# A change to a kernel

A Trainium2 kernel in raw Bass. Each change is traced through the code before it is run; then its result is given, and at the end why.

## The inputs

From the reference program:

~~~python
D_MODEL = 2048
BATCH = 1
SEQ = 256
DEPTH = 2
N_EVEN = (DEPTH + 1) // 2
N_ODD = DEPTH // 2
N_MEM = 256
ROPE_THETA = 500000.0
ROT_FRAC = 4
EPS = 1e-6
Q_BLOCK = 128
MLA_HEADS = 8
MLA_Q_RANK = 512
MLA_KV_RANK = 256
MLA_NOPE = 128
MLA_ROPE = 64
MLA_V = 128
MOBA_HEADS = 8
MOBA_DH = 128
MOBA_BLOCK = 256
MOBA_TOPK = 3
MOBA_QCHUNK = 32
SWA_HEADS = 16
SWA_KV_HEADS = 2
SWA_DH = 64
SWA_WINDOW = 128
DIL_HEADS = 6
DIL_DH = 128
DIL_PATTERNS = ((128, 1), (512, 4), (2048, 16))
MEM_HEADS = 4
MEM_DH = 128
MEMQ_W = MEM_HEADS * MEM_DH
EVEN_VW = MLA_HEADS * MLA_V + MOBA_HEADS * MOBA_DH + MEMQ_W
EVEN_SPLITS = (MLA_Q_RANK, MLA_KV_RANK, MLA_ROPE, 3 * MOBA_HEADS * MOBA_DH, MEMQ_W, EVEN_VW)
EVEN_IN = sum(EVEN_SPLITS)
ODD_VW = SWA_HEADS * SWA_DH + DIL_HEADS * DIL_DH + MEMQ_W
ODD_SPLITS = ((SWA_HEADS + 2 * SWA_KV_HEADS) * SWA_DH, 3 * DIL_HEADS * DIL_DH, MEMQ_W, ODD_VW)
ODD_IN = sum(ODD_SPLITS)
GRID_W = 64
CTX_LEN = 256
N_MIXERS = 2
N_LRU = (DEPTH + 1) // 2
def setup_inputs(seed=0):
    out = dict(first_inputs(seed))
    for name, value in second_inputs(seed + 1).items():
        if name != "x":
            out[name + "_2"] = value
    return out
def setup_inputs(seed=0):
    import zlib
    import numpy as np
    out = dict(_drawn_inputs(seed))
    spreads = {}
    factors = {'ev_norm_g': 8.0,
     'ev_q_norm_g': 8.0,
     'ev_kv_norm_g': 8.0,
     'ev_mem_norm_g': 8.0,
     'od_norm_g': 8.0,
     'od_sinks': 33.362,
     'od_mem_norm_g': 8.0,
     'final_norm_g': 2.807,
     'lru_conv_b_2': 3.117,
     'lru_gate_b_2': 25.695,
     'att_q_norm_2': 8.0,
     'att_k_norm_2': 8.0,
     'att_lambda_2': 6.981,
     'att_subln_2': 4.822}
    for name, (base, spread) in spreads.items():
        noise = np.random.default_rng([zlib.crc32(name.encode()), seed]).standard_normal(out[name].shape)
        drawn = base * np.exp(spread * noise) if base else spread * noise
        out[name] = __import__('jax').numpy.asarray(drawn.astype(out[name].dtype))
    for name, factor in factors.items():
        out[name] = (out[name] * factor).astype(out[name].dtype)
    return out
~~~

## The kernel

This version passes the check below. Parts that the changes do not touch are left out, as marked.

~~~python
import math
from contextlib import ExitStack
import numpy as np
import concourse.bass as bass
from concourse import mybir
F32 = mybir.dt.float32
F32R = mybir.dt.float32r
ACT = mybir.ActivationFunctionType
ALU = mybir.AluOpType
AX = mybir.AxisListType.X
P = 128
SEQ = 256
D = 2048
KT = D // P
# ... lines 15 to 17 left out
MLA_HEADS, MLA_QR, MLA_KVR, NOPE, ROPE, MLA_DV = 8, 512, 256, 128, 64, 128
MOBA_HEADS, DH = 8, 128
MEM_HEADS = 4
MEMW = MEM_HEADS * DH
EV_VW = MLA_HEADS * MLA_DV + MOBA_HEADS * DH + MEMW
EV_CKV = MLA_QR
EV_KPE = EV_CKV + MLA_KVR
EV_LAT = EV_KPE + ROPE
EV_QKV = 0
EV_QM = EV_QKV + 3 * MOBA_HEADS * DH
EV_GATE = EV_QM + MEMW
EV_W = EV_GATE + EV_VW
# ... lines 30 to 33 left out
OD_VC = OD_KC + SWA_KV * SWA_DH
# ... lines 35 to 38 left out
OD_GATE = OD_QM + MEMW
OD_VW = SWA_HEADS * SWA_DH + DIL_HEADS * DH + MEMW
OD_IN = OD_GATE + OD_VW
EV_QA = EV_QKV
EV_KVA = EV_QA + MLA_HEADS * (NOPE + ROPE)
# ... lines 44 to 47 left out
CHUNK = 512
SLOTS = 8
HIS = 4
UNIT = 2 * CHUNK
CONSTS = {}
MASKW = P + SEQ
def _lay_consts():
    at = 0
# ... lines 56 to 62 left out
def shape_constants():
    out = np.zeros((P, NCONST), np.float32)
    def put(name, a):
        at, width = CONSTS[name]
# ... lines 67 to 104 left out
    for _name, _, _n in _tile:
# ... lines 106 to 120 left out
EV_Y_B = MLA_HEADS
EV_Y_M = MLA_HEADS + MOBA_HEADS
OD_Y_D = SWA_HEADS * SWA_DH // P
OD_Y_M = OD_Y_D + DIL_HEADS
SC128, SC64 = DH ** -0.5, SWA_DH ** -0.5
MEM_EV = Heads("mem_ev", "plain", EV_QM, 0, MEMW, EV_GATE + EV_Y_M * P, EV_Y_M, None, SC128, mem=0)
MOBA = Heads("moba", "plain", EV_QKV, EV_QKV + 1024, EV_QKV + 2048, EV_GATE + EV_Y_B * P, EV_Y_B, "causal", SC128)
MLA = Heads("mla", "mla", EV_QA, EV_KVA, EV_KVA + NOPE, EV_GATE, 0, "causal", (NOPE + ROPE) ** -0.5)
SWA = [Heads(f"swa{j}", "swa", 512 * j, j, OD_VC + 64 * j, OD_GATE + 512 * j, 4 * j, "swa", SC64, sink=8 * j) for j in range(2)]
# ... lines 130 to 135 stand in the diff
MOD_CHUNK = [(0, m) for m in range(12)] + [(1, m) for m in range(N_HOST, 8)] + [(1, 11)]
MOD_SLOTS = 4
MOD_COLS = 2 * MOD_SLOTS
ROUND_AT = (0, 4, 8, 12, 16, 18, 19)
# ... lines 140 to 154 stand in the diff
        places = [1, 3]
    if pairs and before_head:
        places[-1] = n
    for k in range(n + 1):
# ... lines 159 to 171 stand in the diff
    return turns
def chunk_units(stage, chunks, per=8):
    return [(stage, per * c + j) for c in chunks for j in range(per)]
# ... lines 175 to 198 stand in the diff
for _stage in ("mkv0", "mkv1", "ev_a"):
    _queue(chunk_units(_stage, range(2)))
_queue(EV_FIRST)
_queue(EV_SECOND)
for _turn in EV_TURNS:
    for _gap in _turn.gaps:
        _queue(_gap)
_queue(chunk_units("ukv", range(4), 1))
# ... lines 207 to 222 left out
for _stage, _n in (("od_out", 36), ("lru_in", 64), ("lru_out", 40), ("att_in", 128), ("att_out", 32)):
    for _u in range(_n):
# ... lines 225 to 227 left out
        if _stage == "att_in" and _u >= 32 and _u % 32 in GATE_BEHIND:
            _queue([("gate_mod", _u // 32 * 8 - 8 + _u % 32 // 2)])
POS = {unit: at for at, unit in enumerate(RING)}
assert len(POS) == len(RING)
UNIT0 = {stage: POS[stage, 0] for stage in ("od_out", "lru_in", "lru_out", "att_in", "att_out")}
LO_BY = []
def shared_lo(name, u):
    return name == "lru_out" and u < 2 or u % 2 == 1 and (name == "lru_out" and u >= 32 or name == "att_in" and u < 16)
SPLIT_BEFORE = []
# ... lines 237 to 243 stand in the diff
    LO_BY.append((_pool, _made[_pool]))
    _made[_pool] += 1
SPLIT_UNITS = [U for U, by in enumerate(LO_BY) if by is not None]
AHEAD = 5
MEM_PIECES = ((0, 256), (256, 512), (512, 1024), (1024, 1536), (1536, 2048))
MEM_BEFORE = {0: 0, 1: 1, 2: 2, 4: 3, 6: 4}
def mem_piece(j):
    return next(n for n, (first, end) in enumerate(MEM_PIECES) if first <= 2 * P * j < end)
GATES_AT = 15872
ATT_RING, ATT_SPLIT = 40, 32
GATE_TAKEN = 1
def att_at(i, u):
# ... lines 256 to 262 stand in the diff
def units_of(stage):
    return CHUNK_UNITS.get(stage, 8)
def multiplied(stage, c):
    return max(POS[stage, u] for u in range(c * units_of(stage), (c + 1) * units_of(stage))) + 1
def unit_width(stage, u):
    if stage == "ev_a" and u >= 8:
# ... lines 269 to 274 left out
for _g, _chunk in enumerate(EVICTED):
    if _g < 6:
        BANKS[_chunk] = (2 * (_g % 2), 2 * (_g % 2) + 1)
    elif _chunk == ("od_b", OD_PRE[0]):
        BANKS[_chunk] = (2, 7)
        _turned = 0
    else:
        BANKS[_chunk] = (_turned % 3, (_turned + 1) % 3)
# ... lines 283 to 291 stand in the diff
    g = EVICTED.index((stage, c))
    held = [2 * e + w + 1 for e in range(g) for w in range(2) if BANKS[EVICTED[e]][w] == BANKS[stage, c][m]]
    return max(held) if held else 0
def rows_free(bank, before):
    return max(2 * e + w + 1 for e in range(EVICTED.index(before)) for w in range(2) if BANKS[EVICTED[e]][w] == bank)
def gate_chunk(turn):
    h, i = turn.heads, turn.i
    if h is MEM_OD:
# ... lines 300 to 319 left out
ROUNDS_BEFORE_MLA = sum(POS["mod", round_end(r)] < POS["ukv", 0] for r in range(N_ROUND))
# ... lines 321 to 324 left out
def build(nc, t, consts, out):
    ctx = ExitStack()
    with ctx:
        def sb(name, shape, dtype=F32, owner=ctx):
            return owner.enter_context(nc.sbuf_tensor(name, shape, dtype))
        def sem(name):
            return ctx.enter_context(nc.semaphore(name))
        GROWS = nc.dram_tensor("gate_rows", [3, D], F32).ap()
        PS = ctx.enter_context(nc.psum_tensor("ps", [P, 8, CHUNK], F32))
# ... lines 334 to 336 left out
        CS = sb("cond_t", [P, 2 * KT + 32])
        SEL = sb("row_sums", [P, 1])
        MODT = sb("mod_t", [P, 2, 48, 2])
# ... lines 340 to 342 left out
        SC = sb("scalars", [P, 512])
# ... lines 344 to 347 left out
        with ExitStack() as first:
# ... lines 349 to 356 left out
            HB = sb("proj", [P, 12800], owner=first)
# ... lines 358 to 368 left out
        def raw(U, n=UNIT):
            return RA[:, U % SLOTS, 0:n]
        def high(U, n=UNIT):
            return WH[:, SPLIT_BEFORE[U] % HIS, 0:n]
        def low(U, n=UNIT):
            return WL[:, U % SLOTS, 0:n]
        def const(name):
            at, width = CONSTS[name]
# ... lines 377 to 381 left out
        def at(v, i=None, per=0):
# ... lines 383 to 391 left out
        MKV = MKVB[:].rearrange("p (l t c) -> p l t c", l=2, t=TT)
        HE = HB[:, 0:TT * EV_W].rearrange("p (t c) -> p t c", c=EV_W)
        HO = HB[:, 0:TT * OD_IN].rearrange("p (t c) -> p t c", c=OD_IN)
        MEMX = MEMB[:].rearrange("p (t d) -> p t d", t=TT)
        GR = GRB[:].rearrange("p (v c) -> p v c", c=P)
        HQ = AR[:, 0:TT * EV_LAT].rearrange("p (t c) -> p t c", c=EV_LAT)
# ... lines 398 to 410 left out
        MODS_EV, MODS_OD = HB[:, TT * EV_W:TT * EV_W + CHUNK], a_qrt
# ... lines 412 to 420 left out
        HSC = l_hs.rearrange("p (d s) -> p d s", d=2)
        LTMP = l_hs
        LA = LAF.rearrange("p (d s) -> p d s", d=2)
        LW = LWF.rearrange("p (d s) -> p d s", d=2)
        LTAB = SC[:, 164:164 + 18 * 12].rearrange("p (k j) -> p k j", j=12)
        BV = SC[:, 380:404].rearrange("p (b j) -> p b j", b=2)
# ... lines 427 to 432 stand in the diff
        G_LAT, G_CTX, G_ATT = BUF[:, 12288:14336], BUF[:, 14336:16384], BUF[:, 0:D]
        TMP_G = G_LAT.rearrange("p (j c) -> p j c", j=4)
        XCH, XCL = GX[:, 0:CHUNK], GX[:, CHUNK:2 * CHUNK]
        GWH = GX[:, 2 * CHUNK:3 * CHUNK].rearrange("p (j d) -> p j d", j=4)
        d_qk, d_v, d_g, d_y, d_qkt, d_e, d_pt, d_os = carve(BUF, 0, (3072, 2048, 1024, 4096, 3072, 2048, 1024, 1024))
# ... lines 438 to 445 left out
        HACC = (BUF[:, 0:2 * CHUNK].rearrange("p (w c) -> p w c", w=2), BUF[:, 6144:6144 + 2 * CHUNK].rearrange("p (w c) -> p w c", w=2))
        GACC = d_y[:, 3 * 1024:3 * 1024 + CHUNK]
# ... lines 448 to 451 left out
        s_mem = [sem(f"mem_landed{q}") for q in range(len(MEM_PIECES))]
        s_warm = sem("warm_operand_zeroed")
        s_first_rows, s_second_rows = sem("first_vector_rows_loaded"), sem("second_vector_rows_loaded")
        s_const, s_consta, s_rows, s_x, s_bc, s_ctx, s_fg, s_cx2, s_out = map(sem, (
            "const_loaded", "first_const_loaded", "vector_rows_loaded", "x_loaded", "bcast_loaded",
            "ctx_loaded", "final_g_loaded", "ctx_loaded_again", "out_stored"))
        s_w = [sem(f"weights_landed{j}") for j in range(SLOTS)]
        s_hi, s_lo, s_lop, s_wused = map(sem, ("weights_hi", "weights_lo_by_vector", "weights_lo_by_gpsimd", "weight_units_used"))
        s_vt, s_vec, s_cond, s_cs, s_cz = map(sem, ("vectors_transposed", "vectors_ready", "cond_hi", "cond_ready", "cond_spaced"))
        s_sq, s_sqc, s_ms, s_rt, s_rs = map(sem, ("squares_summed", "chunk_squares_summed", "mean_square", "root_taken", "rstd_ready"))
        s_xn, s_xt, s_tmp, s_xh, s_xl = map(sem, ("rows_normalized", "rows_transposed", "features_scaled", "features_hi", "features_lo"))
        s_mraw, s_mh, s_ml = map(sem, ("second_mem_features_scaled", "second_mem_features_hi", "second_mem_features_lo"))
        s_gd, s_ge, s_rh, s_re = map(sem, ("chunk_first_tile_done", "chunk_evicted", "residual_gated", "residual_added"))
        s_rope, s_kpe, s_kpt = map(sem, ("rope_done", "kpe_transposed", "kpe_ready"))
        s_kd, s_kdt, s_kts, s_t1, s_qk, s_sc, s_sm, s_mx, s_ex, s_pt, s_pe, s_o, s_rl, s_ys, s_yt, s_yh, s_ye = map(sem, (
            "swa_keys_doubled", "swa_keys_transposed", "swa_keys_ready", "head_qk_transposed", "head_qk_ready", "head_scores",
            "head_masked", "head_max", "head_exp", "head_p_transposed", "head_p_ready", "head_out", "head_recip", "head_y",
            "y_pair_transposed", "y_pair_hi", "y_pair_lo"))
# ... lines 470 to 475 stand in the diff
            "lru_decay_ready", "lru_exp_ready", "lru_table_ready", "x_times_final_g", "rows0_chunk_normalized", "rows1_chunk_normalized"))
        SQUARED = np.cumsum([2, 2, 4, 2, 2]).tolist()
        s_gw = [sem(f"gate_weights_landed{b}") for b in range(2)]
        s_ri = sem("last_gates_taken")
        s_gxh, s_gxl = map(sem, ("gate_operands_hi", "gate_operands_lo"))
        s_cv, s_xc, s_gt, s_sg, s_gs, s_ab, s_w2a, s_w2, s_sqr, s_ix, s_b, s_sn, s_hsum, s_y, s_bv = map(sem, (
            "lru_conv_tap", "lru_conv", "lru_gates", "lru_sigmoids", "lru_silu", "lru_a", "lru_a2", "lru_1ma2", "lru_sqrt",
            "lru_ix", "lru_b", "lru_scan", "lru_sum", "lru_y", "lru_block_vectors"))
        s_yhi, s_ylo = map(sem, ("y_hi", "y_lo"))
        s_gst, s_gbr, s_gcol = map(sem, ("gate_columns_stored", "gate_rows_loaded", "gate_columns_ready"))
        s_dqe, s_dstep, s_tstep, s_pstep, s_dm, s_dp0, s_qn = map(sem, (
            "diff_chunk_evicted", "diff_head_step", "diff_tail_step", "diff_prep_step", "diff_qk_ms", "diff_qk_root", "diff_qk_normal"))
        s_e1, s_e2, s_e3, s_e4, s_e5, s_e8, s_e9, s_e10, s_e11, s_oe = map(sem, (
            "diff_qk_transposed", "diff_qk_ready", "diff_scores", "diff_max", "diff_exp", "diff_weights",
            "diff_w_transposed", "diff_w_ready", "diff_o", "diff_o_ready"))
        s_om, s_or, s_oy, s_dyt, s_dye = map(sem, ("diff_o_ms", "diff_o_root", "diff_y", "diff_y_transposed", "diff_y_ready"))
        s_osq = sem("diff_o_square")
# ... lines 493 to 500 left out
        def landed(U, i=None, per=0):
            return at(16 * (U // SLOTS + 1), i, 16 * per // SLOTS)
        def lo_made(U, i=None, per=0, turns=0):
            pool, before = LO_BY[U]
            per = ATT_SPLIT if per == ATT_RING else per
            return s_lop if pool else s_lo, at(before + 1 - turns * per, i, per)
        def raw_free(U, i=None, per=0, turns=0):
            return s_wused, at(U + 1 - turns * per, i, per)
        @block.sync
        def _(sp):
            sp.dma_start(ident, consts[:, 0:P]).then_inc(s_const, 16)
            def unit(U, w, k0, nk, col, n, i=None, per=0):
                dst = raw(U, nk * n).rearrange("p (k n) -> p k n", k=nk)
# ... lines 514 to 519 stand in the diff
                src = w.rearrange("(k p) n -> p k n", p=P)[:, k0:k0 + nk, bass.ds(cols, n)]
# ... lines 521 to 527 stand in the diff
                    unit(U, t["ev_w_in"][0], 2 * j, 2, EV_CKV * c, EV_LAT - EV_CKV if c else CHUNK)
                elif stage == "od_c":
                    unit(U, t["od_w_in"][0], 2 * j, 2, OD_IN // CHUNK * CHUNK, OD_IN % CHUNK)
                else:
                    name, col = {"mkv0": ("ev_w_mem_kv", 0), "mkv1": ("od_w_mem_kv", 0), "ev_b": ("ev_w_in", EV_LAT), "uq": ("ev_w_uq", 0),
                                 "ukv": ("ev_w_ukv", 0), "ev_out": ("ev_w_out", 0), "od_b": ("od_w_in", 0), "od_out": ("od_w_out", 0)}[stage]
                    unit(U, t[name][0], 2 * j, 2, col + c * CHUNK, CHUNK)
            mem = t["mem"].rearrange("b (t p) d -> p (b t) d", p=P)
            for U, (stage, u) in enumerate(RING[:FIRST_LOOPED]):
                if U in MEM_BEFORE:
                    n = MEM_BEFORE[U]
                    cols = slice(*MEM_PIECES[n])
                    sp.dma_start(MEMX[:, :, cols], mem[:, :, cols]).then_inc(s_mem[n], 16)
                weights(U, stage, u)
                if U == 7:
                    for v, tile in enumerate(VECTORS[1:], 1):
                        row = 0
                        for name, layer, n in tile:
# ... lines 546 to 549 left out
                            sp.dma_start(GR[row:row + n, v, :], src.rearrange("(r c) -> r c", c=P)).then_inc(s_rows, 16)
                            row += n
                if U == 9:
                    sp.dma_start(SUBG, t["att_subln_2"][0].unsqueeze(0).to_broadcast([P, 128])).then_inc(s_bc, 16)
                    sp.dma_start(QG, t["att_q_norm_2"][0].unsqueeze(0).to_broadcast([P, 64])).then_inc(s_bc, 16)
                    sp.dma_start(KG, t["att_k_norm_2"][0].unsqueeze(0).to_broadcast([P, 64])).then_inc(s_bc, 16)
                    sp.dma_start(LV, t["att_lambda_2"][0].rearrange("a b -> (a b)").unsqueeze(0).to_broadcast([P, 256])).then_inc(s_bc, 16)
                    sp.dma_start(SINK, t["od_sinks"][0].unsqueeze(0).to_broadcast([P, 16])).then_inc(s_bc, 16)
                if U in (10, 12):
                    half = slice((U - 10) * CHUNK, (U - 8) * CHUNK)
                    sp.dma_start(X[:, :, half], t["x"].rearrange("b (t p) d -> p (b t) d", p=P)[:, :, half]).then_inc(s_x, 16)
                if U == 14:
                    sp.dma_start(CSTA[:], consts[:, NCONST_ALL:NCONST]).then_inc(s_consta, 16)
                    sp.dma_start(CST[:, P:NCONST_ALL], consts[:, P:NCONST_ALL]).then_inc(s_consta, 16)
            gwv = t["lru_gate_w_2"][0].rearrange("d g n c e -> c d g n e")
            lw = t["lru_w_in_2"][0]
            def lru_units(i):
                loop = i is not None
                for b in range(2):
# ... lines 569 to 573 left out
                    if loop:
                        sp.wait_ge(s_gt, i * 2 + b - 1)
                    else:
                        sp.wait_ge(s_xn, 1)
                    for d in range(2):
                        for g in range(2):
                            sp.dma_start(GW[:, b, d * 2 + g, :], gwv[:, d, g, bass.ds(n, 1), :]).then_inc(s_gw[b], 16)
# ... lines 581 to 584 left out
            sp.wait_ge(s_modd, ROUNDS_OF_EVEN)
# ... lines 586 to 605 left out
            for j, (c, u) in enumerate(OUT_UNITS[:16]):
                if j == 6:
                    sp.wait_ge(s_modd, N_ROUND)
                    sp.wait_ge(s_gcol, GROUPS - 1)
# ... lines 610 to 615 left out
            for c in range(4):
                cols = slice(c * CHUNK, (c + 1) * CHUNK)
                if c < 3:
                    sp.wait_ge(s_re, RES0["att_out"] + c + 1)
                    sp.dma_start(ov[:, :, cols], X[:, :, cols]).then_inc(s_out, 16)
                else:
                    for tt in range(TT):
                        sp.wait_ge(s_re, RES0["att_out"] + 4 + tt)
                        sp.dma_start(ov[:, tt, cols], X[:, tt, cols]).then_inc(s_out, 16)
            sp.wait_ge(s_out, 80)
        @block.tensor
        def _(pe):
            def split_ready(U, i=None, per=0):
                pe.wait_ge(*lo_made(U, i, per))
            def multiply(U, k0, nk, kt, n, tiles, x, i=None, per=0, hold=None, order=None, tile_done=None):
                split_ready(U, i, per)
                stage, g = RING[U - GATE_TAKEN] if U >= GATE_TAKEN else (None, 0)
                if stage == "gate_mod":
                    pe.wait_ge(s_gm, at(2 * g + 2, i, 16))
# ... lines 635 to 645 left out
                mm.then_inc(s_wused, used_by(U))
            def product(stage, c, kt, n, tiles, x, i=None, per=0):
                units = -(-kt // 2)
                for u in range(units):
                    multiply(POS[stage, c * units + u], 2 * u, min(2, kt - 2 * u), kt, n, tiles, x, i, per)
            def xt(k, m):
                cols = slice(k * SEQ + m * P, k * SEQ + (m + 1) * P)
# ... lines 653 to 687 left out
            def tiles_of(rows):
                return lambda tt, k: rows[:, tt, k * P:(k + 1) * P]
            def features_ready(ahead=0):
                pe.wait_ge(s_xl, fills[0] - ahead)
            MB = 3
            def fill_mod(u):
                m, j = divmod(u, 8)
                r = next(n for n in range(N_ROUND) if m in round_chunks(n))
                slot = m - ROUND_AT[r]
# ... lines 697 to 702 stand in the diff
                    mm = pe.matmul(PS[g:g + MOD_COLS, MB, :], CZ[:, first:first + MOD_COLS], raw(U)[:, k % 2 * CHUNK:(k % 2 + 1) * CHUNK],
                                   start=(slot == 0 and k < 4), stop=(m == round_chunks(r)[-1] and k >= KT - 4))
                mm.then_inc(s_wused, 1)
            def sum_mod(r, bank=MB):
                pe.wait_ge(s_mods, r + 1)
                rows = MODS_EV if r < ROUNDS_OF_EVEN else MODS_OD
                for j in range(4):
                    mm = pe.transpose(PS[:, bank, j * P:(j + 1) * P], rows[:, j * P:(j + 1) * P], ident)
                mm.then_inc(s_modt, 1)
            def y_transposes_of(layer, p):
                j = YT_AT[layer, p]
                bank = YT[j][2]
                H, gate = (HE, EV_GATE) if layer == "ev" else (HO, OD_GATE)
# ... lines 716 to 718 left out
                for k in range(2):
                    for tt in range(TT):
                        c = gate + (2 * p + k) * P
                        mm = pe.transpose(PS[:, bank, (k * TT + tt) * P:(k * TT + tt + 1) * P], H[:, tt, c:c + P], ident)
                mm.then_inc(s_yt, 1)
            def fill(units):
                for stage, u in units:
                    if POS[stage, u] in SUMS_BY:
# ... lines 727 to 732 stand in the diff
                        project(stage, u)
            def head_turn(turn):
                h, i, n0 = turn.heads, turn.i, 2 * turn.number
                H = HE if turn.even else HO
                width = {"mla": NOPE + ROPE}.get(h.kind, P)
                kv_width = {"mla": NOPE + MLA_DV}.get(h.kind, P)
# ... lines 739 to 741 left out
                else:
                    pe.wait_ge(s_ge, evicted("ev_b", 6) if turn.even else evicted("od_b", 7))
                if h is MLA:
                    pe.wait_ge(s_ge, evicted("ukv", i))
                for a in range(1 if h.pair else 2):
# ... lines 747 to 749 left out
                    if not h.pair:
                        for tt in range(TT):
                            k = h.k + (2 * i + a) * kv_width
                            rows = H[:, tt, k:k + P] if h.mem is None else MKV[:, h.mem, tt, k:k + P]
# ... lines 754 to 777 left out
                if h is MLA:
                    for tt in range(TT):
                        for a in range(2):
                            n, half = h.s_width(tt), slice(ROPE * a, ROPE * (a + 1))
# ... lines 782 to 801 left out
                for a in range(2):
                    pe.wait_ge(s_pe, n0 + a + 1)
                    v = h.v if h.pair else h.v + (2 * i + a) * kv_width
                    for tt in range(TT):
                        kts = [kt for kt, t_ in h.blocks if t_ == tt]
                        for kt in kts:
                            rows = H[:, kt, v:v + w] if h.mem is None else MKV[:, h.mem, kt, v:v + w]
# ... lines 809 to 815 left out
                if turn is MLA_TURNS[1]:
                    pe.wait_ge(s_ge, evicted("ukv", 3))
                    pe.wait_ge(s_mods, ROUNDS_BEFORE_MLA)
# ... lines 819 to 830 left out
            def mem1(k, m):
                cols = slice(k * SEQ + m * P, k * SEQ + (m + 1) * P)
# ... lines 833 to 899 left out
            def x_added(c):
                return lambda j: pe.wait_ge(s_re, RES0["ev_out"] + c + 1)
# ... lines 902 to 908 left out
            pe.wait_ge(s_re, RES0["ev_out"] + 3)
# ... lines 910 to 919 left out
            pe.wait_ge(s_ge, evicted("od_b", 0))
# ... lines 921 to 953 left out
            def lru_first(part, half, lat):
                U = UNIT0["lru_in"] + part * 2 + half
                split_ready(U)
                if not lat:
                    pe.wait_ge(s_xl, FEATURES_CTX + (4 if half else 8))
# ... lines 959 to 970 left out
                if lat:
                    mm.then_inc(s_wused, 1)
# ... lines 973 to 996 left out
            def lru_products(b, i=None):
                n = lambda plus: at(b + plus, i, 2)
                pe.wait_ge(s_xc, n(1))
                for part in range(2):
                    if part:
                        pe.wait_ge(s_gs, n(1))
                    for half in range(2):
# ... lines 1004 to 1014 left out
                        mm.then_inc(s_wused, 1)
# ... lines 1016 to 1220 left out
        def _(act):
            row = 0
            for name, layer, n in VECTORS[0]:
                act.dma_start(GR[row:row + n, 0, :], t[name][layer].rearrange("(r c) -> r c", c=P)).then_inc(s_second_rows if row else s_first_rows, 16)
# ... lines 1225 to 1274 left out
            def evict(stage, c):
                act.wait_ge(s_gd, EVICTED.index((stage, c)) + 1)
                r, j0, n, silu = {"mkv0": 0, "mkv1": 0, "ev_a": 1, "ev_b": 1, "uq": 2, "ukv": 2, "od_b": 3, "od_c": 3}[stage], 0, CHUNK, False
                cols = slice(c * CHUNK, (c + 1) * CHUNK)
                if stage in ("mkv0", "mkv1"):
                    rows = MKV[:, 0 if stage == "mkv0" else 1]
                elif stage == "ev_a":
                    rows, cols, n = HQ, slice(EV_CKV, EV_LAT) if c else slice(0, MLA_QR), EV_LAT - EV_CKV if c else MLA_QR
                elif stage == "ev_b":
                    rows, silu = HE, c >= EV_GATE // CHUNK
                elif stage == "uq":
                    rows, cols = HE, slice(EV_QA + c * CHUNK, EV_QA + (c + 1) * CHUNK)
                elif stage == "ukv":
                    rows, j0, cols = HE, 2, slice(EV_KVA + c * CHUNK, EV_KVA + (c + 1) * CHUNK)
                elif stage == "od_b":
                    rows, silu = HO, c >= OD_GATE // CHUNK
                else:
                    rows, silu, n, cols = HO, True, OD_IN % CHUNK, slice(OD_IN // CHUNK * CHUNK, OD_IN)
                if stage in ("uq", "od_b"):
                    act.wait_ge(s_rs, r + 1)
                for m in range(TT):
                    if m:
                        act.wait_ge(s_wused, multiplied(stage, c))
# ... lines 1298 to 1365 left out
            for u in range(8, 16):
                hi_to(5 + u)
                if u == 13:
                    act.wait_ge(s_cond, 1)
                    act.wait_ge(s_vec, 5)
                    act.activation(CS[:, 0:2 * KT].rearrange("p (k v) -> p k v", v=2), GT[:, VEC_AT["c_2"]:VEC_AT["c_2"] + 32].rearrange("p (v k) -> p k v", v=2), ACT.Silu).then_inc(s_cs, 1)
                if u == 15:
                    act.wait_ge(s_lam, 1)
                    act.activation(SC[:, 0:32], SC[:, 0:32], ACT.Exp, scale=-1.0)
                    act.activation(SC[:, 64:66], SC[:, 64:66], ACT.Exp).then_inc(s_exl, 1)
# ... lines 1376 to 1477 left out
            def rows1_normalized(c):
                cols = slice(c * CHUNK, (c + 1) * CHUNK)
                act.activation(XN[:, 1, cols], XG[:, 1, cols], ACT.Copy, scale=ST[:, 5, 3:4]).then_inc(s_xn1, 1)
# ... lines 1481 to 1519 left out
            def last_lru_block():
                act.wait_ge(s_wused, UNIT0["lru_out"])
# ... lines 1522 to 1589 left out
            def take_chunk(i, part, dest, tiles, bank, silu=False):
                if isinstance(i, int):
                    act.wait_ge(s_wused, att_at(i - silu, 8 * part + 7) + 1)
                else:
                    act.wait_ge(s_wused, i * ATT_RING + (att_at(i, 8 * part + 7) + 1 - (ATT_RING if silu else 0)))
# ... lines 1595 to 1703 left out
        def _(dve):
# ... lines 1705 to 1709 left out
            def lo(U, n=UNIT, i=None, per=0):
                dve.wait_ge(s_hi, at(SPLIT_BEFORE[U] + 1, i, ATT_SPLIT if per == ATT_RING else per))
# ... lines 1712 to 1731 left out
            def mean_square_of_chunks(r, sums_of, summed):
                dve.wait_ge(s_sqc, summed)
                link(dve.tensor_reduce(ST[:, r, 0:TT], sums_of, AX, ALU.add))
                dve.tensor_scalar(ST[:, r, 0:TT], ST[:, r, 0:TT], 1.0 / D, EPS, ALU.mult, ALU.add).then_inc(s_ms, 1)
# ... lines 1736 to 1750 left out
            def rope(name, x, table, rot, lead, scratch=lambda tt: (ROT_A, ROT_B), dests=None):
                tab = const(table).rearrange("p (t z c) -> p t z c", t=TT, z=2)
                half = rot // 2
                heads = math.prod(lead)
# ... lines 1755 to 1773 left out
            def residual_add(stage, c):
                dve.wait_ge(s_wused, multiplied(stage, c))
                for m in range(TT):
                    x = X[:, m, c * CHUNK:(c + 1) * CHUNK]
                    bank = 4 + m if (stage, c) == ("ev_out", 1) else 2 * (c % 2) + m if stage == "od_out" else ((0, 1), None, (2, 6), (0, 1))[c][m]
                    ins = dve.tensor_tensor(out=x, in0=PS[:, bank, :], in1=x, op=ALU.add)
                ins.then_inc(s_re, 1)
            def mod_rows(r):
                dve.wait_ge(s_wused, POS["mod", round_end(r)] + 1)
# ... lines 1783 to 1790 stand in the diff
                for w in range(2):
                    ins = dve.tensor_reduce(cols[:, :, w].rearrange("p (s b) -> p s b", b=4),
                                            parts[:, :, :, w:2 * n:2].rearrange("p b g s -> p s b g"), AX, ALU.add)
# ... lines 1794 to 1799 stand in the diff
                    half = u // 8 - 4
                    dve.wait_ge(s_ge, evicted("ev_b", 2 + half))
                    rope(f"moba{half}", lambda tt: HE[:, tt, 0:2048].rearrange("p (z h c) -> p z h c", z=2, c=DH)[:, :, 4 * half:4 * half + 4, 0:32],
                         "r32", 32, (2, 4))
                elif (stage, u) == ("ukv", 0):
                    dve.wait_ge(s_ge, evicted("uq", 2))
                    qa = heads(HE, EV_QA, EV_KVA, NOPE + ROPE)
# ... lines 1807 to 1809 left out
                elif (stage, u) == ("od_b", 8 * 8 + 1):
                    dve.wait_ge(s_ge, evicted("od_b", 2))
# ... lines 1812 to 1814 left out
                elif (stage, u) == ("od_b", 8 * 3 + 1):
                    dve.wait_ge(s_ge, evicted("od_b", 1))
                    q1 = heads(HO, 512, 1024, SWA_DH)
                    rope("swa1", lambda tt: q1(tt)[:, :, 0:16], "r16", 16, (8,))
                elif (stage, u) == ("od_b", 8 * 6 + 1):
                    dve.wait_ge(s_ge, evicted("od_b", 5))
                    qd = heads(HO, OD_QD, OD_VD, DH)
                    rope("dil", lambda tt: qd(tt)[:, :, 0:32], "r32", 32, (12,))
            def follow(units):
                for unit in units:
                    U = POS[unit]
# ... lines 1826 to 1831 stand in the diff
            def y_lo_of(layer, p):
                j = YT_AT[layer, p]
                cols = slice(2 * p * SEQ, (2 * p + 2) * SEQ)
                dve.wait_ge(s_yh, j + 1)
                dve.tensor_tensor(out=ATL[:, cols], in0=PS[:, YT[j][2], :], in1=ATH[:, cols].bitcast(F32), op=ALU.subtract).then_inc(s_ye, 1)
            def head_turn(turn):
                h, i, n0 = turn.heads, turn.i, 2 * turn.number
                H = HE if turn.even else HO
# ... lines 1840 to 1876 left out
                for a in range(2):
                    dve.wait_ge(s_o, n0 + a + 1)
                    if h.pair:
                        dve.tensor_tensor(out=LS[:, a, :], in0=LS[:, a, :], in1=ES[:, a, :], op=ALU.add).then_inc(s_l2, 1)
# ... lines 1881 to 1915 left out
            dve.memset(CS[:], 0.0).then_inc(s_cond, 1)
# ... lines 1917 to 1922 left out
            for v, rows in enumerate(VEC_ROWS[1:], 1):
                dve.tensor_copy(GT[:, VEC_COL[v]:VEC_COL[v] + rows], PS[:, 3, v * P:v * P + rows]).then_inc(s_vec, 1)
# ... lines 1925 to 1939 left out
            dve.tensor_reduce(SC[:, 64:66], LVP.rearrange("p (z c) -> p z c", z=2), AX, ALU.add).then_inc(s_lam, 1)
# ... lines 1941 to 1955 left out
            y, z, z2, acc = SC[:, 0:32], SC[:, 68:100], SC[:, 100:132], SC[:, 132:164]
# ... lines 1957 to 1961 left out
            for k in range(15, 0, -2):
                link(dve.tensor_tensor(out=acc, in0=acc, in1=z2, op=ALU.mult))
                link(dve.tensor_scalar(acc, acc, 1.0 / k, None, ALU.add))
            link(dve.tensor_tensor(out=acc, in0=acc, in1=z, op=ALU.mult))
            link(dve.tensor_scalar(z, SC[:, 32:64], 0.0, None, ALU.max))
            link(dve.scalar_tensor_tensor(out=acc, in0=acc, scalar=2.0, in1=z, op0=ALU.mult, op1=ALU.add))
            lo_to(36)
            link(dve.memset(LTAB[:], 0.0))
            for first, n, src in ((0, 4, vec("lru_conv_w_2", 0, 64)), (4, 1, vec("lru_conv_b_2", 0, 16)), (5, 4, vec("lru_gate_b_2", 0, 64))):
# ... lines 1971 to 1977 stand in the diff
            lo_to(52)
            dve.wait_ge(s_consta, 32)
            dve.wait_ge(s_ge, evicted("ev_a", 1))
            rope("kpe", lambda tt: HQ[:, tt, EV_KPE:EV_KPE + ROPE].unsqueeze(1), "mla", ROPE, (1,),
                 dests=lambda tt: [KPE2[:, tt, j * ROPE:(j + 1) * ROPE].unsqueeze(1) for j in range(2)])
# ... lines 1983 to 2032 left out
            dve.wait_ge(s_modd, N_ROUND)
            for l in range(2):
                for w in range(2):
                    j = 2 * l + w
                    dve.scalar_tensor_tensor(out=MSC[:, 16 * j:16 * j + 16], in0=MODT[:, l, KT:2 * KT, w], scalar=1.0,
                                             in1=vec("norm_g_2", 16 * l, 16), op0=ALU.add, op1=ALU.mult).then_inc(s_msc, 1)
# ... lines 2039 to 2080 left out
            def rows0_normalized(c):
                cols = slice(c * CHUNK, (c + 1) * CHUNK)
                dve.tensor_scalar(XN[:, 0, cols], XG[:, 0, cols], ST[:, 5, 2:3], None, ALU.mult).then_inc(s_xn0, 1)
# ... lines 2084 to 2091 left out
            def conv(n, b):
                dve.wait_ge(s_wused, n(0) * 4 + (UNIT0["lru_in"] + 2))
# ... lines 2094 to 2097 left out
                dve.tensor_scalar(xc, u, taps[:, 2:3], taps[:, 4:5], ALU.mult, ALU.add).then_inc(s_cv, 1)
# ... lines 2099 to 2109 left out
            def decays(n, b):
# ... lines 2111 to 2113 left out
                dve.scalar_tensor_tensor(out=LWF, in0=LTMP, scalar=1.0, in1=LWF, op0=ALU.add, op1=ALU.mult).then_inc(s_w2, 1)
                dve.tensor_tensor(out=SG, in0=PS[:, 2 + b, :], in1=SG, op=ALU.mult).then_inc(s_gs, 1)
            def recur(n):
# ... lines 2117 to 2128 left out
                dve.tensor_tensor(out=HSC[:, 0, :], in0=HSC[:, 0, :], in1=HSC[:, 1, :], op=ALU.add).then_inc(s_hsum, 1)
# ... lines 2130 to 2173 left out
            def hosted(n):
                c, j = divmod(n, 8)
                U = POS["host_mod", n]
                dve.wait_ge(s_w[U % SLOTS], landed(U))
                for k in range(2 * j, 2 * j + 2):
                    for w in range(2):
                        rows, by, acc = raw(U)[:, k % 2 * CHUNK:(k % 2 + 1) * CHUNK], CS[:, 2 * k + w:2 * k + w + 1], HACC[c][:, w, :]
# ... lines 2181 to 2186 left out
            def hosted_columns(c, bank):
                first = VEC_AT["mod_b_2"] + 48 + 4 * c
                dve.wait_ge(s_hs, c + 1)
                dve.tensor_tensor(out=MODT[:, 1, 4 * c:4 * c + 4, :], in0=PS[:, bank, 0:8].rearrange("p (k w) -> p k w", w=2),
                                  in1=GT[:, first:first + 4].unsqueeze(2).to_broadcast([P, 4, 2]), op=ALU.add).then_inc(s_hcol, 1)
# ... lines 2192 to 2198 left out
            def gated_residual(stage, c, used, tiles, gates, bank, rows, scratch, again=0):
                cols = slice(c * CHUNK, (c + 1) * CHUNK)
                q = RES0[stage] + c + again
                dve.wait_ge(s_wused, used)
                dve.wait_ge(s_gbr, rows)
# ... lines 2204 to 2260 left out
            def gate_mod(i, g):
                fixed = isinstance(i, int)
                U = POS["gate_mod", 8 * (i if fixed else 0) + g]
                if fixed:
                    dve.wait_ge(s_w[U % SLOTS], landed(U))
                else:
                    dve.wait_ge(s_w[U % SLOTS], landed(U, i, ATT_RING))
                for k in range(2 * g, 2 * g + 2):
                    rows, by, acc = raw(U)[:, k % 2 * CHUNK:(k % 2 + 1) * CHUNK], CS[:, 2 * k:2 * k + 1], GACC
# ... lines 2270 to 2275 left out
            def gate_columns(i):
# ... lines 2277 to 2282 left out
                dve.tensor_tensor(out=dest, in0=PS[:, 7, 2 * P:2 * P + 4], in1=bias, op=ALU.add).then_inc(s_gcol, 1)
# ... lines 2284 to 2286 left out
            def combine(i, s, link):
# ... lines 2288 to 2292 left out
                dve.scalar_tensor_tensor(out=DE[:, a, 0, :], in0=DE[:, a, 0, :], scalar=RL[:, a, 0:1], in1=DE[:, a, 1, :],
                                         op0=ALU.mult, op1=ALU.add).then_inc(s_e8, 1)
# ... lines 2295 to 2299 left out
            def outputs_square(i, link):
# ... lines 2301 to 2303 left out
                dve.tensor_scalar(DS8, DS8, 1.0 / P, EPS, ALU.mult, ALU.add).then_inc(s_om, 1)
# ... lines 2305 to 2312 left out
            def qk_square(i, link):
# ... lines 2314 to 2316 left out
                dve.tensor_scalar(DS48, DS48, 1.0 / ATT_DH, EPS, ALU.mult, ALU.add).then_inc(s_dm, 1)
# ... lines 2318 to 2421 left out
            dve.tensor_scalar(DS8, DS8, 1.0 / P, EPS, ALU.mult, ALU.add).then_inc(s_om, 1)
# ... lines 2423 to 2457 left out
        def _(pool):
            def weights_lo(U, i=None):
                pool.wait_ge(s_hi, at(SPLIT_BEFORE[U] + 1, i, 8))
# ... lines 2461 to 2469 left out
            def lru_ix(b, i=None):
                pool.wait_ge(s_sg, at(b + 2, i, 2))
# ... lines 2472 to 2476 left out
            for c in range(3):
                cols = slice(c * CHUNK, (c + 1) * CHUNK)
# ... lines 2479 to 2519 left out
~~~

## The check

Each version is built for the chip and then run in the instruction-level simulator with its race detector on. The run must end, and the outputs must be finite and agree with the reference within bounds. A version can fail by a data race, a semaphore race, a deadlock, NaN or inf, wrong values, a read of memory that it has not written, or a refusal by the build. The simulator fills memory that was never written with NaN and refuses most reads of bytes that still belong to an earlier tile.

## Change 1, to the kernel above

~~~diff
--- before.py
+++ after.py
@@ -130,6 +130,7 @@
 DIL = Heads("dil", "plain", OD_QD, OD_KD, OD_VD, OD_GATE + OD_Y_D * P, OD_Y_D, "dil", SC128)
 MEM_OD = Heads("mem_od", "plain", OD_QM, 0, MEMW, OD_GATE + OD_Y_M * P, OD_Y_M, None, SC128, mem=1)
 N_MOD = 19
+SUMMED = (3, 7, 11, 15)
 N_HOST = 2
 HOST_BEHIND = [u for u in range(5, 24) if u not in (8, 16, 20)]
 assert len(HOST_BEHIND) == 8 * N_HOST
@@ -140,15 +141,16 @@
 N_ROUND = len(ROUND_AT) - 1
 ROUNDS_OF_EVEN = 3
 def round_chunks(r):
-    return range(ROUND_AT[r], ROUND_AT[r + 1])
+    return [m for m in range(ROUND_AT[r], ROUND_AT[r + 1]) if m not in SUMMED]
 def round_end(r):
     return 8 * round_chunks(r)[-1] + 7
 class Turn:
     def __init__(self, number, heads, i, gaps):
         self.number, self.heads, self.i, self.gaps = number, heads, i, gaps
         self.even = heads in (MEM_EV, MOBA, MLA)
-MOD_UNITS = iter(range(8 * N_MOD))
-def with_mod(units, pairs, before_head=False):
+MOD_UNITS = iter([8 * m + j for m in range(N_MOD) if m not in SUMMED for j in range(8)])
+SUMMED_UNITS = iter([8 * m + j for m in SUMMED for j in range(8)])
+def with_mod(units, pairs, before_head=False, summed=()):
     out, n = [], len(units)
     places = [-(-(j + 1) * n // (pairs + 1)) for j in range(pairs)]
     if pairs == 2 and n in (3, 4):
@@ -159,13 +161,15 @@
         for _ in range(places.count(k)):
             out += [("mod", next(MOD_UNITS)), ("mod", next(MOD_UNITS))]
         out += units[k:k + 1]
+        if k in summed:
+            out.append(("sum_mod", next(SUMMED_UNITS)))
     return out
 def lay_turns(first, plan, units):
     turns, at = [], 0
-    for j, (heads, i, counts, pairs) in enumerate(plan):
+    for j, (heads, i, counts, pairs, summed) in enumerate(plan):
         gaps = []
-        for count, p in zip(counts, pairs):
-            gaps.append(with_mod(units[at:at + count], p, True))
+        for count, p, behind in zip(counts, pairs, summed):
+            gaps.append(with_mod(units[at:at + count], p, True, behind))
             at += count
         turns.append(Turn(first + j, heads, i, gaps))
     assert at == len(units)
@@ -175,24 +179,27 @@
 EV_PRE, OD_PRE = (6, 11), (0, 2)
 EV_FILL, OD_FILL = (0, 2, 4, 9, 1, 3, 5, 10, 7), (9, 1, 3, 4, 5, 6, 10, 11, 7)
 EV_FIRST = chunk_units("ev_b", [6])
-EV_SECOND = with_mod(chunk_units("ev_b", [11]), 4)
-EV_TURNS = lay_turns(0, [(MEM_EV, 0, (3, 4, 4, 3), (1, 2, 1, 1)), (MEM_EV, 1, (3, 4, 4, 3), (1, 2, 1, 1)), (MOBA, 0, (3, 4, 4, 3), (1, 2, 1, 1)),
-                         (MOBA, 1, (3, 4, 3, 3), (1, 2, 1, 1)), (MOBA, 2, (3, 4, 3, 2), (1, 1, 1, 1)), (MOBA, 3, (3, 4, 2, 2), (1, 1, 1, 1))],
+EV_SECOND = with_mod(chunk_units("ev_b", [11]), 3, summed=(5, 7))
+EV_TURNS = lay_turns(0, [(MEM_EV, 0, (3, 4, 4, 3), (1, 1, 1, 1), ((0,), (0,), (0,), ())), (MEM_EV, 1, (3, 4, 4, 3), (1, 1, 1, 1), ((0,), (0,), (0,), ())),
+                         (MOBA, 0, (3, 4, 4, 3), (1, 1, 1, 1), ((), (0,), (0,), ())), (MOBA, 1, (3, 4, 3, 3), (1, 1, 1, 0), ((0,), (0,), (), ())),
+                         (MOBA, 2, (3, 4, 3, 2), (1, 1, 1, 0), ((0,), (0,), (), ())), (MOBA, 3, (3, 4, 2, 2), (1, 1, 1, 0), ((0,), (0,), (), ()))],
                      chunk_units("ev_b", EV_FILL) + chunk_units("uq", range(3), 2))
-MLA_TURNS = lay_turns(6, [(MLA, 0, (1, 2, 1, 0), (0, 0, 0, 0)), (MLA, 1, (1, 2, 1, 0), (0, 0, 0, 0)), (MLA, 2, (1, 1, 1, 0), (0, 0, 0, 0)),
-                          (MLA, 3, (1, 1, 1, 0), (0, 0, 0, 0))],
+NONE = ((), (), (), ())
+MLA_TURNS = lay_turns(6, [(MLA, 0, (1, 2, 1, 0), (0, 0, 0, 0), NONE), (MLA, 1, (1, 2, 1, 0), (0, 0, 0, 0), NONE),
+                          (MLA, 2, (1, 1, 1, 0), (0, 0, 0, 0), NONE), (MLA, 3, (1, 1, 1, 0), (0, 0, 0, 0), NONE)],
                       chunk_units("ev_b", [8]) + [("ev_out", u) for u in (8, 9, 4, 5, 6, 7)])
 OUT_C1 = [("ev_out", 10 + u) for u in range(4, 10)]
-OUT_MID = with_mod(OUT_C1[4:] + [("ev_out", 10 * c + u) for c in range(2) for u in range(4)] + [("ev_out", u) for u in range(20, 32)], 8)
+OUT_MID = with_mod(OUT_C1[4:] + [("ev_out", 10 * c + u) for c in range(2) for u in range(4)] + [("ev_out", u) for u in range(20, 32)], 6,
+                   summed=(4, 7, 10, 13, 16, 19))
 OUT_LAST = with_mod([("ev_out", 38), ("ev_out", 39)], 1)
-OD_FIRST = with_mod(chunk_units("od_b", [0])[2:], 2)
-OD_SECOND = with_mod(chunk_units("od_b", [2]), 2)
-OD_THIRD = with_mod(chunk_units("od_b", [8]), 3)
-OD_TURNS = lay_turns(10, [(SWA[j], i, (1, 3, 2, 1), (0, 1, 1, i % 2)) for j in range(2) for i in range(4)]
-                     + [(DIL, 0, (1, 3, 1, 1), (0, 1, 1, 0)), (DIL, 1, (1, 2, 1, 1), (0, 1, 1, 0)), (DIL, 2, (1, 2, 1, 1), (0, 1, 1, 0)),
-                        (MEM_OD, 0, (1, 1, 1, 1), (0, 1, 1, 0)), (MEM_OD, 1, (1, 2, 1, 0), (0, 0, 0, 0))],
+OD_FIRST = with_mod(chunk_units("od_b", [0])[2:], 1)
+OD_SECOND = with_mod(chunk_units("od_b", [2]), 2, summed=(2,))
+OD_THIRD = with_mod(chunk_units("od_b", [8]), 2, summed=(1,))
+OD_TURNS = lay_turns(10, [(SWA[j], i, (1, 3, 2, 1), (0, 1, 1, 0), ((), (0,) if 4 * j + i < 6 else (), (0,) if 4 * j + i < 2 else (), ())) for j in range(2) for i in range(4)]
+                     + [(DIL, 0, (1, 3, 1, 1), (0, 1, 1, 0), NONE), (DIL, 1, (1, 2, 1, 1), (0, 1, 1, 0), NONE), (DIL, 2, (1, 2, 1, 1), (0, 1, 1, 0), NONE),
+                        (MEM_OD, 0, (1, 1, 1, 1), (0, 1, 1, 0), NONE), (MEM_OD, 1, (1, 2, 1, 0), (0, 0, 0, 0), NONE)],
                      chunk_units("od_b", OD_FILL) + chunk_units("od_c", [0]))
-assert next(MOD_UNITS, None) is None
+assert next(MOD_UNITS, None) is None and next(SUMMED_UNITS, None) is None
 RING = []
 def _queue(units):
     RING.extend(units)
@@ -237,7 +244,7 @@
 _made = [0, 0]
 for _name, _u in RING:
     SPLIT_BEFORE.append(sum(_made))
-    if _name in ("mod", "gate_mod", "host_mod"):
+    if _name in ("mod", "sum_mod", "gate_mod", "host_mod"):
         LO_BY.append(None)
         continue
     _pool = _name == "lru_in" and _u < 8 or shared_lo(_name, _u)
@@ -256,7 +263,7 @@
     n = ATT_SPLIT * ((i if isinstance(i, int) else 0) + 1) + u
     return POS["att_in", n] if n < ATT_SPLIT * GROUPS else POS["att_out", n - ATT_SPLIT * GROUPS]
 def used_by(U):
-    return 2 if U + 1 < len(RING) and RING[U + 1][0] in ("gate_mod", "host_mod") else 1
+    return 2 if U + 1 < len(RING) and RING[U + 1][0] in ("sum_mod", "gate_mod", "host_mod") else 1
 def split_behind(U):
     return min(SPLIT_BEFORE[U + 1] + HIS, SPLIT_BEFORE[U + AHEAD + 1])
 CHUNK_UNITS = {"uq": 2, "ukv": 1, "ev_out": 10, "od_out": 9}
@@ -283,9 +290,17 @@
         _turned += 2
 LAST_OF = {multiplied(*chunk) - 1: chunk for chunk in EVICTED}
 ROWS_BY = {next(s for s in SPLIT_UNITS if s > POS["mod", round_end(r)]): r for r in range(N_ROUND)}
-SUMS_BY = {max(s for s in SPLIT_UNITS if s < POS["mod", round_end(r) + 1]): r for r in range(N_ROUND - 1)}
+SUMS_BY = {max(s for s in SPLIT_UNITS if s < POS["mod", 8 * ROUND_AT[r + 1]]): r for r in range(N_ROUND - 1)}
 SUMS_BY[POS[OD_TURNS[-1].gaps[1][1]]] = N_ROUND - 1
 assert len(ROWS_BY) == len(SUMS_BY) == N_ROUND and all(r <= s for r, s in zip(sorted(ROWS_BY), sorted(SUMS_BY)))
+SUM_ADDED = []
+for _m in SUMMED:
+    _r = next(r for r in range(N_ROUND) if ROUND_AT[r] <= _m < ROUND_AT[r + 1])
+    _u = next(u for name, u in RING[POS["sum_mod", 8 * _m + 7]:] if name == "mod")
+    assert _u % 2 == 0 and 8 * ROUND_AT[_r] < _u <= round_end(_r)
+    SUM_ADDED.append(_u)
+assert sorted(set(SUM_ADDED)) == SUM_ADDED
+assert all(POS["mod", u] < POS["sum_mod", 8 * m] for u, m in zip(SUM_ADDED, SUMMED[1:]))
 def evicted(stage, c):
     return 2 * EVICTED.index((stage, c)) + 2
 def bank_free(stage, c, m):
@@ -427,6 +442,10 @@
         NSINK = SC[:, 404:436].rearrange("p (h t) -> p h t", t=TT)
         NLAM = SC[:, 436:437]
         CZ = SC[:, 0:(KT + 1) * MOD_COLS - 2]
+        OZ = SC[:, 140:139 + 2 * MOD_COLS]
+        def summed_rows(n):
+            H, c = (HE, 8) if SUM_ADDED[n] <= round_end(ROUNDS_BEFORE_MLA - 1) else (HO, 7)
+            return [H[:, w, c * CHUNK:(c + 1) * CHUNK] for w in range(2)]
         SQX, SQL, SQC, SQG = (SC[:, j:j + 8].rearrange("p (t c) -> p t c", t=TT) for j in (72, 56, 64, 80))
         XG, JUNK_C = XN, BUF[:, 16384:16384 + CHUNK]
         MSC = SC[:, 440:504]
@@ -470,6 +489,7 @@
         s_sk, s_sk2, s_l2 = map(sem, ("sink_shifted", "sink_max", "sink_added"))
         s_mods, s_modt, s_modd, s_msc = map(sem, ("mod_rows_ready", "mod_summed", "mod_ready", "mod_scale_ready"))
         s_gm, s_gsum = map(sem, ("gate_mod_step", "gate_summed"))
+        s_am = sem("summed_mod_step")
         s_hm, s_hs, s_hcol = map(sem, ("hosted_mod_step", "hosted_mod_summed", "hosted_mod_ready"))
         s_dve = sem("vector_step")
         s_lam, s_exl, s_ltab, s_xg, s_xn0, s_xn1 = map(sem, (
@@ -514,6 +534,9 @@
                 cols = col if i is None else sp.snap(col)
                 if U + per >= SLOTS:
                     back = U + per - SLOTS
+                    if RING[back][0] == "sum_mod":
+                        m, j = divmod(RING[back][1], 8)
+                        sp.wait_ge(s_am, 32 * SUMMED.index(m) + 4 * (j + 1))
                     if RING[back][0] == "host_mod":
                         sp.wait_ge(s_hm, 4 * (RING[back][1] + 1))
                     sp.wait_ge(*raw_free(back + (GATE_TAKEN if RING[back][0] == "gate_mod" else 0), i, per, 1 if per else 0))
@@ -521,7 +544,7 @@
                 sp.dma_start(dst, src).then_inc(s_w[U % SLOTS], 16)
             def weights(U, stage, u):
                 c, j = divmod(u, units_of(stage))
-                if stage == "mod":
+                if stage in ("mod", "sum_mod"):
                     layer, chunk = MOD_CHUNK[c]
                     unit(U, t["mod_w_2"][layer], 2 * j, 2, chunk * CHUNK, CHUNK)
                 elif stage == "ev_a":
@@ -697,6 +720,15 @@
                 U = POS["mod", u]
                 if slot == 0 and j == 0 and r:
                     pe.wait_ge(s_modd, r)
+                if u in SUM_ADDED:
+                    n = SUM_ADDED.index(u)
+                    at_row = 2 * (SUMMED[n] - ROUND_AT[r])
+                    pe.wait_ge(s_am, 32 * (n + 1))
+                    for w in range(2):
+                        for half in range(2):
+                            g, cols = 64 * w + 32 * half, slice(half * CHUNK // 2, (half + 1) * CHUNK // 2)
+                            pe.matmul(PS[g:g + MOD_COLS, MB, cols], OZ[:, MOD_COLS - 1 - at_row - w:2 * MOD_COLS - 1 - at_row - w],
+                                      summed_rows(n)[w][:, cols], start=False, stop=False)
                 pe.wait_ge(s_w[U % SLOTS], landed(U))
                 for k in range(2 * j, 2 * j + 2):
                     g, first = 32 * (k % 4), (k + 1) * MOD_COLS - 2 - 2 * slot
@@ -727,6 +759,8 @@
                         sum_mod(SUMS_BY[POS[stage, u]])
                     if stage == "mod":
                         fill_mod(u)
+                    elif stage == "sum_mod":
+                        continue
                     elif stage == "ev_out":
                         out_of_even(u)
                     else:
@@ -1783,8 +1817,8 @@
                 dve.tensor_copy(MODS_EV if r < ROUNDS_OF_EVEN else MODS_OD, PS[:, 3, :]).then_inc(s_mods, 1)
             def mod_columns(r, bank=3):
                 dve.wait_ge(s_modt, r + 1)
-                n = len(round_chunks(r))
-                layer, c = MOD_CHUNK[round_chunks(r)[0]]
+                n = ROUND_AT[r + 1] - ROUND_AT[r]
+                layer, c = MOD_CHUNK[ROUND_AT[r]]
                 first = VEC_AT["mod_b_2"] + 48 * layer + 4 * c
                 cols = MODT[:, layer, 4 * c:4 * c + 4 * n, :]
                 parts = PS[:, bank, :].rearrange("p (b g q) -> p b g q", b=4, g=4)
@@ -1794,6 +1828,22 @@
                 link(ins)
                 dve.tensor_tensor(out=cols, in0=cols, in1=GT[:, first:first + 4 * n].unsqueeze(2).to_broadcast([P, 4 * n, 2]),
                                   op=ALU.add).then_inc(s_modd, 1)
+            def summed_mod(u):
+                m, j = divmod(u, 8)
+                n = SUMMED.index(m)
+                U = POS["sum_mod", u]
+                if n and j == 0:
+                    dve.wait_ge(s_wused, POS["mod", SUM_ADDED[n - 1]] + 1)
+                dve.wait_ge(s_w[U % SLOTS], landed(U))
+                for k in range(2 * j, 2 * j + 2):
+                    for w in range(2):
+                        rows, by, acc = raw(U)[:, k % 2 * CHUNK:(k % 2 + 1) * CHUNK], CS[:, 2 * k + w:2 * k + w + 1], summed_rows(n)[w]
+                        if k == 0:
+                            ins = dve.tensor_scalar(acc, rows, by, None, ALU.mult)
+                        else:
+                            dve.wait_ge(s_am, 32 * n + 2 * k + w - 1)
+                            ins = dve.scalar_tensor_tensor(out=acc, in0=rows, scalar=by, in1=acc, op0=ALU.mult, op1=ALU.add)
+                        ins.then_inc(s_am, 1)
             def ropes_behind(stage, u):
                 heads = lambda H, first, end, c: (lambda tt: H[:, tt, first:end].rearrange("p (h c) -> p h c", c=c))
                 if (stage, u) in (("ev_b", 8 * 4 + 1), ("ev_b", 8 * 5 + 1)):
@@ -1826,6 +1876,8 @@
                     if U in ROWS_BY:
                         mod_rows(ROWS_BY[U])
                     lo_to(split_behind(U - 1))
+                    if unit[0] == "sum_mod":
+                        summed_mod(unit[1])
                     ropes_behind(*unit)
                     if U in SUMS_BY:
                         mod_columns(SUMS_BY[U])
@@ -1971,7 +2023,9 @@
                 dve.tensor_copy(LTAB[:, 0:KT, first:first + n], src.rearrange("p (j k) -> p k j", j=n))
             link(dve.tensor_scalar(LTAB[:, 0:KT, 9:11], acc.rearrange("p (d k) -> p k d", d=2), -LRU_C, None, ALU.mult))
             dve.sem_inc(s_ltab, 1)
+            dve.memset(OZ, 0.0)
             link(dve.memset(CZ, 0.0))
+            dve.memset(OZ[:, MOD_COLS - 1:MOD_COLS], 1.0)
             dve.wait_ge(s_cs, 1)
             dve.tensor_copy(CZ[:, MOD_COLS - 2:].rearrange("p (k q) -> p k q", q=MOD_COLS)[:, :, 0:2],
                             CS[:, 0:2 * KT].rearrange("p (k v) -> p k v", v=2)).then_inc(s_cz, 1)
~~~

### Trace

1. Hunks in order.
- `SUMMED = (3, 7, 11, 15)`: the last chunk of rounds 0 to 3.
- `round_chunks`, `MOD_UNITS`, `SUMMED_UNITS`, `with_mod`, `lay_turns`: four chunks leave the PE mod list and become `sum_mod` units.
- Plans: pair counts and places of `sum_mod`.
- `LO_BY`, `used_by`: no split for `sum_mod`; the unit in front increments `s_wused` by 2.
- `SUMS_BY`, `SUM_ADDED`: positions and assertions.
- `OZ` = SC columns 140:155; `summed_rows` = HE chunk 8 or HO chunk 7; semaphore `s_am`.
- SP: wait on `s_am` before a slot is refilled; loads for `sum_mod`.
- PE: `fill_mod` adds four matmuls into bank 3; `fill` skips `sum_mod`.
- DVE: `mod_columns` count, `summed_mod`, the call in `follow`, memsets of `OZ`.

2. Counts. Mod units are 15 × 8 = 120, so 60 pairs. The plans give 3 + (4+4+4+3+3+3 = 21) + 6 + 1 + 1 + 2 + 2 + (16+6+2 = 24) = 60. Summed units are 32: 2 + (3+3+2+2+2+2 = 14) + 6 + 1 + 1 + (6+2 = 8) = 32. The iterator assertion holds.

3. Do the `SUM_ADDED` assertions hold? Chunk 3's eighth unit is in MEM_EV 1, gap 2, after 3+4+1+1 = 9 pairs. The next pair is the tenth, so u = 18, between 0 and 23. Chunk 7's eighth is in MOBA 3, gap 1, after 22 pairs: u = 52, between 32 and 55. Chunk 11's eighth is in `OD_THIRD` behind unit 1; places there are 3 and 6, so pair 35 follows: u = 84, between 64 and 87. Chunk 15's eighth is in SWA turn 5, gap 1, after 46 pairs: u = 116, between 96 and 119. All are even. Mod 18 precedes chunk 7's first unit in MOBA 0, mod 52 precedes OUT_MID, and mod 84 precedes the odd turns. Every assertion holds.

4. Are `ROWS_BY` and `SUMS_BY` distinct and ordered? Round ends fall at pairs 12, 24, 36, 48, 56 and 60. Split units stand between each and the next pair; for round 1 the sum now hangs on OUT_MID's fourth split, as the first of six places is ceil(22/7) = 4. `OD_TURNS[-1].gaps[1]` still has two units.

5. Is the added row right? `OZ` has 15 columns with 1.0 at column 7. The slice starts at 7 − at_row − w, so its 1.0 is at output row at_row + w, which is 2·slot + w. For chunk 3, at_row = 6: slices 1:9 and 0:8, inside 15. Each accumulator is a [128, 512] partial over k; a column of ones sums the partitions. `mod_columns` sums over the four groups, so putting half 0 in one group and half 1 in another counts each column once. Its n stays 4, from `ROUND_AT`. The values agree.

6. Could `start=False` meet clear bits? The Trainium skill's PSUM page says such a matmul adds only where an earlier one set the bit in that quadrant and column. Units 0 and 1 of slot 0 start each of the four groups twice over... correction: `k < 4` covers k = 0 to 3, one start for each group. The added unit is even and above 8·ROUND_AT, so at least two units in; all four quadrants are set over 512 columns. The last stop is still at round_end.

7. DVE chain: op number 2k+w of chunk n waits for 32n + 2k + w − 1, exactly the completion of number 2k+w−2 on the same accumulator. For n=0, k=1, w=0 that is 1; for k=15, w=1 it is 30. PE waits for 32(n+1), which is all 32 ops. Rewriting for n = 1 or 3 first waits for the earlier mod unit's `s_wused`. Ordered.

8. Slot reuse. A `sum_mod` is counted in `s_wused` by the preceding unit, possibly before DVE reads it. Does SP overwrite it? `sp.wait_ge(s_am, 32 * SUMMED.index(m) + 4 * (j + 1))` requires the four ops of that unit. Every `sum_mod` is appended after a nonempty `units[k:k+1]`, so never directly behind a mod unit, whose increment is a literal 1. `multiply` uses `used_by(U)`. The body of `out_of_even` is left out; whether it passes through `multiply` is not printed.

9. Accumulator memory, n = 0 and 1: HE columns 4096:4608 in both tiles. ev_b chunk 8 is absent from `EV_FILL` and runs in the MLA turns, after mod 52. Its eviction waits `s_gd` from a later PE instruction. The first writes are `tensor_scalar` with no read. Earlier contents of HB have readers before the landed wait, which follows SP's wait for unit U−8.

10. n = 2 and 3: HO chunk 7 is HB 3584:4096 and 9984:10496. As HE these are gates of MLA heads 0 to 3 in tile 0 and of heads 2 to 5 in tile 1 (3840:4352). Does a y still needed get overwritten? Pair 3 begins at 4352, which is HB 10496 in tile 1, just past the end. Pairs 0 to 2 must be transposed already; the first write is behind `("ev_out", 2)`, the unit consuming pair 2. DVE's `y_lo_of` waits on `s_yh`, after the transposes; its call sites are left out. In between, od_b chunks 0, 2 and 8 write HB 0:512, 1024:1536, 4096:4608 and their tile 1 twins from 6400, 7424 and 10496: disjoint. Chunk 7 is last in `OD_FILL`, after mod 116.

11. `OZ` lies on `acc` (132:164). `acc`'s last printed reader is the linked `LTAB` write, so the memset comes after it. The linked `CZ` memset stands between the zero and the one. `CZ` ends at 134 and `LTAB` begins at 164. PE reads `OZ` only after `s_am`, incremented by later DVE work. `CS` is ready through `s_cs` before the `CZ` copy.

12. Deadlock? `fill_mod(18)` waits for DVE's eighth unit, placed earlier in the same gap. DVE reaches it through `follow`, whose `lo_to(split_behind(U - 1))` goes at most to unit U+4, needing slot U−4, already consumed by DVE. No cycle appears in the printed lines.

13. Forecast: the index, count and ordering checks close. The riskiest new access is the chunk 11 accumulator over the MLA gates; its placement behind `("ev_out", 2)` and the exact bounds at 10496, with the `s_yh` wait, close it as far as printed. A pass is expected, with the left-out bodies as the remaining doubt.

Verdict before the run: it passes the check (chance of passing: 73 in 100).

### Result

The version passed the check.

## Why change 1 passed

A near version read memory that it had not written, or went out of bounds:

~~~text
RuntimeError: Attempt to read data for sbuf tensor mod_t (id: 11) accessed memory that's partially uninitialized
~~~

From that version to this one:

~~~diff
--- before.py
+++ after.py
@@ -1818,6 +1818,6 @@
             def mod_columns(r, bank=3):
                 dve.wait_ge(s_modt, r + 1)
-                n = len(round_chunks(r))
-                layer, c = MOD_CHUNK[round_chunks(r)[0]]
+                n = ROUND_AT[r + 1] - ROUND_AT[r]
+                layer, c = MOD_CHUNK[ROUND_AT[r]]
                 first = VEC_AT["mod_b_2"] + 48 * layer + 4 * c
                 cols = MODT[:, layer, 4 * c:4 * c + 4 * n, :]
~~~

The place most easily broken is `mod_columns`. The change drops chunks 3, 7, 11 and 15 from `round_chunks`, but their rows still reach bank 3: four matmuls through `OZ` add the sums of the two accumulators at output rows 6 and 7. The columns must still be taken out as four chunks, and `n = ROUND_AT[r + 1] - ROUND_AT[r]` does that.

The near version used `len(round_chunks(r))`, which is 3 in rounds 0 to 3. `cols` then spans 12 of 16 columns, so `MODT` columns 12:16, 28:32 and 44:48 of layer 0 and 20:24 of layer 1 are never written. The message names `mod_t` as partially uninitialized, but not the reader. A printed one is the `MSC` line, reading `MODT[:, l, KT:2 * KT, w]`, that is 16:32 with two of the gaps inside; it is likely this or a left-out reader. The other differing line, `MOD_CHUNK[ROUND_AT[r]]`, gives the same value in both versions, since only last chunks are dropped.

The deciding rule, that a read of unwritten bytes is refused, comes from the message and the check. That the matmuls add is supported by the PSUM page of the Trainium skill: all four quadrants' bits are set by units 0 and 1 of the round.

On a chip. No chip run of this version is shown, and a pass in the simulator leaves that open.

The trace in hindsight. The forecast was right. Step 5 decided it: "Its n stays 4, from `ROUND_AT`" is exactly what the near version lacked, though the step does not follow the columns to a reader. Step 12 is false in "already consumed by DVE": slot U−4 is freed through `raw_free`, which waits on `s_wused`, raised by PE; only a `sum_mod` slot adds the wait on `s_am`. The counts of 60 pairs and 32 summed units, and the units 18, 52, 84 and 116, recount correctly. Steps 8 and 10 rest on left-out bodies (`out_of_even`, the calls of `y_lo_of`), and step 9's account of HB's earlier readers is a guess. The pass settles these for the simulator only.

To carry over. When a change removes some items from a list but their results still arrive by another path, check every use of the list's length, and follow the output columns of the removed items to their writer and first reader.
